# A change to a kernel

A Trainium2 kernel in Tile for eight cores. Each change is traced through the code before it is run; then its result is given, and at the end why.

## The inputs

From the reference program:

~~~python
D_MODEL = 1024
BATCH = 1
SEQ = 512
DEPTH = 1
CONV_DIM = 512
CONV_WIDTH = 31
GLA_HEADS = 4
GLA_DK = 128
GLA_DV = 256
GLA_LOWRANK = 16
GLA_TAU = 16.0
GLA_CHUNK = 64
QK_DIM = GLA_HEADS * GLA_DK
V_DIM = GLA_HEADS * GLA_DV
N_BRANCH = 2
N_GROUPS = 4
EXPERTS_PER_GROUP = 8
N_EXPERTS = N_GROUPS * EXPERTS_PER_GROUP
TOP_K = 2
D_EXPERT = 512
EPS = 1e-6
N_MOD = 6
IN_SIZES = (2 * CONV_DIM, QK_DIM, QK_DIM, V_DIM, V_DIM, GLA_LOWRANK, N_BRANCH * D_MODEL)
IN_DIM = 2 * CONV_DIM + 2 * QK_DIM + 2 * V_DIM + GLA_LOWRANK + N_BRANCH * D_MODEL
kernel_name = "hybrid_conv_gla_hmoe_adaln_block"
_drawn_inputs = setup_float32
def setup_float32(seed: int = 0) -> dict:
    key = jax.random.key(0)
    ks = jax.random.split(key, 32)
    f32 = jnp.float32
    L, D = DEPTH, D_MODEL
    def nrm(k, shape, scale):
        return jax.random.normal(k, shape, f32) * scale
    def gain(k, shape):
        return 1.0 + 0.05 * jax.random.normal(k, shape, f32)
    return {
        "x": jax.random.normal(ks[0], (BATCH, SEQ, D), f32),
        "c": jax.random.normal(ks[1], (BATCH, D), f32),
        "w_ada": nrm(ks[2], (L, D, N_MOD * D), 0.5 * D ** -0.5),
        "b_ada": nrm(ks[3], (L, N_MOD * D), 0.02),
        "g_norm1": gain(ks[4], (L, D)),
        "w_in": nrm(ks[5], (L, D, IN_DIM), D ** -0.5),
        "w_dw": nrm(ks[6], (L, CONV_WIDTH, 1, CONV_DIM), CONV_WIDTH ** -0.5),
        "b_dw": nrm(ks[7], (L, CONV_DIM), 0.02),
        "g_conv_ln": gain(ks[8], (L, CONV_DIM)),
        "b_conv_ln": nrm(ks[9], (L, CONV_DIM), 0.02),
        "w_conv_pw": nrm(ks[10], (L, CONV_DIM, D), CONV_DIM ** -0.5),
        "b_conv_pw": nrm(ks[11], (L, D), 0.02),
        "w_a2": nrm(ks[12], (L, GLA_LOWRANK, QK_DIM), GLA_LOWRANK ** -0.5),
        "b_a2": nrm(ks[13], (L, QK_DIM), 0.02),
        "g_gla_norm": gain(ks[14], (L, V_DIM)),
        "w_gla_o": nrm(ks[15], (L, V_DIM, D), V_DIM ** -0.5),
        "w_out": nrm(ks[16], (L, D, D), D ** -0.5),
        "g_norm2": gain(ks[17], (L, D)),
        "w_router_g": nrm(ks[18], (L, D, N_GROUPS), D ** -0.5),
        "b_router_g": nrm(ks[19], (L, N_GROUPS), 0.01),
        "w_router_e": nrm(ks[20], (L, D, N_EXPERTS), D ** -0.5),
        "b_router_e": nrm(ks[21], (L, N_EXPERTS), 0.01),
        "w1": nrm(ks[22], (L, N_EXPERTS, D, D_EXPERT), D ** -0.5),
        "w3": nrm(ks[23], (L, N_EXPERTS, D, D_EXPERT), D ** -0.5),
        "w2": nrm(ks[24], (L, N_EXPERTS, D_EXPERT, D), D_EXPERT ** -0.5),
        "w_ada_f": nrm(ks[25], (D, 2 * D), 0.5 * D ** -0.5),
        "b_ada_f": nrm(ks[26], (2 * D,), 0.02),
        "g_final": gain(ks[27], (D,)),
    }
def setup_float32(seed=0):
    import zlib
    import numpy as np
    out = dict(_drawn_inputs(seed))
    spreads = {}
    factors = {'b_ada': 3.148,
     'g_norm1': 4.174,
     'b_dw': 8.0,
     'g_conv_ln': 6.823,
     'b_conv_ln': 23.778,
     'b_conv_pw': 23.677,
     'b_a2': 8.0,
     'g_gla_norm': 7.477,
     'g_norm2': 3.353,
     'b_router_g': 8.0,
     'b_router_e': 31.064}
    for name, (base, spread) in spreads.items():
        noise = np.random.default_rng([zlib.crc32(name.encode()), seed]).standard_normal(out[name].shape)
        drawn = base * np.exp(spread * noise) if base else spread * noise
        out[name] = __import__('jax').numpy.asarray(drawn.astype(out[name].dtype))
    for name, factor in factors.items():
        out[name] = (out[name] * factor).astype(out[name].dtype)
    return out
def setup_inputs():
    return {k: jnp.asarray(v).astype(jnp.bfloat16) for k, v in setup_float32(0).items()}
~~~

## The kernel

This version passes the check below. Parts that the changes do not touch are left out, as marked.

~~~python
import numpy as np
import concourse.bass as bass
import concourse.tile as tile
from concourse import mybir
from concourse.replica_groups import CoreAddress, get_dma_mask_from_physical, logical_to_physical_core_id
F32, F16, BF = mybir.dt.float32, mybir.dt.float16, mybir.dt.bfloat16
AF = mybir.ActivationFunctionType
OP = mybir.AluOpType
G8 = [list(range(8))]
ALL = ("core_a", "core_b", "hbm")
D, S, CAP = 1024, 512, 64
EPS = 1e-6
def input_shard_spec():
    return {
        "c": (None, ALL),
        "w_ada": (None, ALL, None),
        "w_ada_f": (ALL, None),
        "w_dw": (None, None, None, ALL),
        "b_dw": (None, ALL),
        "g_conv_ln": (None, ALL),
        "b_conv_ln": (None, ALL),
        "w_conv_pw": (None, None, ALL),
# ... lines 23 to 30 left out
    }
def _pack(cols, dt):
    off, parts, o = {}, [], 0
    for k, v in cols.items():
        off[k] = (o, v.shape[1])
        o += v.shape[1]
        parts.append(v)
    return np.concatenate(parts, 1).astype(dt), off
def _consts():
# ... lines 40 to 52 left out
    a = {
# ... lines 54 to 63 left out
        "pos": np.tile((np.arange(64)[:, None] < np.arange(64)[None, :]) * 1.0, (2, 2)),
        "iota": np.tile(np.arange(1, CAP + 1)[None, :], (128, 1)),
# ... lines 66 to 72 left out
    def __init__(self, eng, tc):
        self._e, self._tc = eng, tc
    def __getattr__(self, n):
        f = getattr(self._e, n)
        def g(*a, **k):
            r = f(*a, **k)
            if hasattr(r, "ins"):
                self._tc.keep_in_program_order(r)
            return r
        return g
def kernel(tc: tile.TileContext, ins: dict, outs: list) -> None:
    nc = tc.nc
    V, A, T, P, SP = (Pin(e, tc) for e in (nc.vector, nc.scalar, nc.tensor, nc.gpsimd, nc.sync))
# ... lines 86 to 100 left out
    ):
        def t(shape, dt, name, tag=None, bufs=1):
            return sb.tile(shape, dt, name=name, tag=tag or name, bufs=bufs)
        def tmp(name, p=128, dt=F32):
            return sb.tile([p, 512], dt, name=name, tag="tmp", bufs=8)
        def ps(shape, dt=F32, name="p"):
            return pp.tile(shape, dt, name=name, tag="ps", bufs=8)
        loads = []
        def after(load, what):
            tc.add_manual_dep(load.ins, what.ins.name, mybir.DependencyInfo(mybir.DependencyClass.Sync, mybir.DependencyReason.DATA), reason="order of exchanges and loads")
        def ld(out_, in_, window=4):
            r_ = SP.dma_start(out=out_, in_=in_)
            if window and len(loads) >= window:
                tc.add_manual_dep(r_.ins, loads[-window].ins.name, mybir.DependencyInfo(mybir.DependencyClass.Sync, mybir.DependencyReason.DATA), reason="paced")
            if window:
                loads.append(r_)
            return r_
        modr = t([32, 512], F32, "modr")
        modr2 = t([96, 512], F32, "modr2")
        lnr = t([16, 512], F16, "lnr")
        oga = t([128, 8, 512], F16, "oga")
        ogr = [oga[:, 4 * i:4 * i + 4].rearrange("p a (b f) -> p (a b) f", b=2) for i in range(2)]
        ogf_ = oga[:].rearrange("p a f -> p (a f)").bitcast(BF)
        yr = [ogf_[:, 0:2048].rearrange("p (r f) -> p r f", r=8), ogf_[:, 2048:4096].rearrange("p (r f) -> p r f", r=8)]
        u2a = t([128, 8, 512], F16, "u2a")
        u2r = u2a[:]
        zall = u2a[:, 0:4].rearrange("p a (b f) -> p (a b) f", b=2)
        fr = [u2a[:, 4 * i:4 * i + 4].rearrange("p a (b f) -> p (a b) f", b=2).bitcast(BF) for i in range(2)]
        mTr = t([128, 8, 64], F16, "mTr")
        cbr = t([128, 8, 4], F32, "cbr")
        shared = [modr, modr2, lnr, oga, u2a, mTr, cbr]
        cA = t(list(cA_.shape), F16, "cA")
        cB = t(list(cB_.shape), F32, "cB")
        cC = t([32, 4], F32, "cC")
        kA = {k: cA[:, o:o + n] for k, (o, n) in oA.items()}
        kB = {k: cB[:, o:o + n] for k, (o, n) in oB.items()}
        ident, ones = kA["ident"], kA["ones"]
        x_sb = t([128, 4, 1024], BF, "x_sb", tag="w1_2")
        csb = t([128, 1], BF, "csb")
# ... lines 140 to 146 left out
        def table(func):
            A.activation(out=dm[:], in_=eps[0:1], func=func)
# ... lines 149 to 156 left out
        def win(c0, n):
            return w_in[0, :, bass.ds(c0, n)].rearrange("(k p) f -> p k f", p=128)
        wqk = t([128, 8, 256], BF, "wqk", tag="w2_1")
        wv = t([128, 8, 256], BF, "wv", tag="w3_1")
        wcr = t([128, 2, 8, 128], BF, "wcr")
# ... lines 162 to 172 left out
        small += [(brr[:, 0:4], ins["b_router_g"][:, :]), (brr[:, 4:36], ins["b_router_e"][:, :])]
        small += [(xo[64 * hf:64 * hf + 64, :].rearrange("p (i f) -> p i f", i=2), ins["x"][0, bass.ds(pid * 64, 64), :].rearrange("p (i h f) -> p i h f", i=2, h=2)[:, :, hf]) for hf in range(2)]
        small = iter(small)
        def little():
            for d_, s_ in [next(small, (None, None))]:
                if d_ is not None:
                    ld(d_, s_, 0)
        ld(cA[:], cAd[:], 0)
        ld(csb[:], ins["c"].rearrange("o (p f) -> (o p) f", p=128), 0)
# ... lines 182 to 188 left out
        P.dma_start(out=vt[8:9, :], in_=ins["g_gla_norm"][:, :])
        P.dma_start(out=vt[9:10, :], in_=ins["b_conv_pw"][:, :])
        for n_, k_ in enumerate(("b_dw", "g_conv_ln", "b_conv_ln")):
            P.dma_start(out=vt[10 + n_:11 + n_, :].rearrange("o (t f) -> o t f", t=2), in_=ins[k_].unsqueeze(1).to_broadcast([1, 2, 64]) if hasattr(ins[k_], "unsqueeze") else ins[k_][:, :].unsqueeze(1).to_broadcast([1, 2, 64]))
        P.dma_start(out=vt[16:32, 0:64], in_=ins["w_dw"][0, 0:31:2, 0, :])
        P.dma_start(out=vt[17:32, 64:128], in_=ins["w_dw"][0, 1:31:2, 0, :])
        cc_cm = tc.collective(replica_groups=G8, shared_outs=[x_[:] for x_ in shared], sems=18)
        cc = cc_cm.__enter__()
        sems = iter(cc.sems)
        def gather(dst, src, pat):
            s = next(sems)
            inc = cc.remote_dma_broadcast_einops(dst, src, remote_sem=s, repeat=pat)
            cc.wait_inc(s, inc, acquire=[dst])
        def a2a(dst, src, pat):
            s = next(sems)
            inc = cc.remote_dma_broadcast_einops(dst, src, remote_sem=s, rearrange=pat)
            cc.wait_inc(s, inc, acquire=[dst])
        wz = ps([128, 512], name="wz")
        def warm(n):
            for _ in range(n):
                T.matmul(wz[:], lhsT=ident, rhs=cA[:, 0:512], start=True, stop=True)
        warm(6)
        th = t([128, 1], F32, "cth")
        A.activation(out=th[:], in_=csb[:], func=AF.Tanh, scale=0.5)
        ch = t([128, 1], F32, "chalf")
        V.tensor_scalar(out=ch[:], in0=csb[:], scalar1=0.5, scalar2=None, op0=OP.mult)
        ca = t([128, 1], F32, "ca")
        V.scalar_tensor_tensor(out=ca[:], in0=th[:], scalar=1.0, in1=ch[:], op0=OP.add, op1=OP.mult)
        ca32 = t([128, 32], F16, "ca32")
        V.tensor_copy(out=ca32[:], in_=ca[:].to_broadcast([128, 32]))
        ARS = AF.Abs_reciprocal_sqrt
        def mod_partial(wt, dst, eng=None):
            pm = ps([128, 512], name="pm")
            for j in range(4):
                last = T.matmul(pm[32 * j:32 * j + 32, :], lhsT=ca32[:], rhs=wt[:, 512 * j:512 * j + 512], start=True, stop=True, tile_position=(0, 32 * j))
            if eng is V:
                V.tensor_copy(out=dst, in_=pm[:])
            else:
                A.copy(out=dst, in_=pm[:])
            return last
# ... lines 229 to 232 left out
        junk2 = t([128, 1024], F16, "junk2")
# ... lines 234 to 236 left out
        def norm(i):
            V.tensor_scalar(out=xn[:, i], in0=x_sb[:, i], scalar1=rsx[:, i:i + 1], scalar2=None, op0=OP.mult)
# ... lines 239 to 265 left out
        A.activation(out=xn[:, 1], in_=x_sb[:, 1], func=AF.Copy, scale=rsx[:, 1:2])
# ... lines 267 to 271 left out
        def transposes(i):
            for k in range(8):
                T.transpose(xT[k // 2][:, k % 2, 128 * i:128 * i + 128], xn[:, i, 128 * k:128 * k + 128], ident)
# ... lines 275 to 278 left out
        A.copy(out=vT[:], in_=pvt[:])
# ... lines 280 to 294 left out
        V.scalar_tensor_tensor(out=A1[:].rearrange("p (j i) -> p j i", j=2), in0=pv[:, 2:4, :], scalar=1.0, in1=g1s.rearrange("p (j i) -> p j i", j=2), op0=OP.add, op1=OP.mult)
        V.tensor_copy(out=sh1[:].rearrange("p (j i) -> p j i", j=2), in_=pv[:, 0:2, :])
        uT = t([128, 8, 512], F16, "uT")
# ... lines 298 to 303 left out
        V.tensor_scalar(out=lgh[:, 0:2], in0=vT[:, 11:13], scalar1=0.5, scalar2=None, op0=OP.mult)
        V.tensor_scalar(out=lgh[:, 2:3], in0=vT[:, 11:12], scalar1=-0.5, scalar2=None, op0=OP.mult)
        V.tensor_scalar(out=gh[:], in0=ggl, scalar1=0.5, scalar2=None, op0=OP.mult)
# ... lines 307 to 312 left out
        wpw = t([128, 8, 128], BF, "wpw")
        wgo = t([128, 8, 128], BF, "wgo")
# ... lines 315 to 320 left out
        def ld1(tile_, w, e):
            src = ins[w][0, e].rearrange("(k p) f -> p k f", p=128)
            k_, f_ = src.shape[1:]
            for j in range(k_):
                for c in range(0, f_, 512):
                    ld(tile_[:, j, c:c + 512], src[:, j, c:c + 512], 7)
# ... lines 327 to 335 left out
        for _ in range(2):
# ... lines 337 to 366 left out
        def projT(w, c0, name, order=range(8), mid=None):
            p_ = ps([128, 512], name=name)
            for n_, k in enumerate(order):
                T.matmul(p_[:], lhsT=w[:, k, c0:c0 + 128], rhs=uT[:, k], start=(n_ == 0), stop=(n_ == 7))
                if n_ == 3 and mid is not None:
                    mid()
            return p_
# ... lines 374 to 380 left out
        A.activation(out=a1[:], in_=pa[:], func=AF.Identity, bias=kA["e16"])
        pg = ps([128, 4, 128], name="pg")
        ls = t([128, 4, 128], F16, "ls")
        def decay_logits():
            for i in range(4):
                T.matmul(pg[:, i], lhsT=a1[:, 128 * i:128 * i + 128], rhs=wa2f[:], start=True, stop=True)
        pc = projT(wcg, 0, "pc", mid=decay_logits)
        A.activation(out=ls[:], in_=pg[:], func=AF.Softplus, scale=-1.0)
        table(AF.Exp)
        sg = tmp("sg", 64)
        A.activation(out=sg[:], in_=pc[64:128, :], func=AF.Tanh, scale=0.5)
        V.scalar_tensor_tensor(out=zp[0:64, 30:542], in0=sg[:], scalar=1.0, in1=pc[0:64, :], op0=OP.add, op1=OP.mult)
        dg = t([128, 16, 64], F16, "dg")
        P.tensor_tensor(out=dg[:], in0=kA["dident"].unsqueeze(1).to_broadcast([128, 16, 64]), in1=vT[:, 16:32].unsqueeze(2).to_broadcast([128, 16, 64]), op=OP.mult)
        P.tensor_copy(out=zp[64:128, 31:543], in_=zp[0:64, 30:542])
        pk = projT(wqk, 128, "pk")
        k16 = t([128, 3, 128], F16, "k16")
        A.copy(out=k16[:], in_=pk.rearrange("p (c i) -> p c i", c=4)[:, 0:3])
# ... lines 399 to 412 left out
        V.tensor_copy(out=bsm[:], in_=pb[:, :, 63:64])
        c2s = (slice(0, 2), slice(2, 4))
        for c2 in c2s:
# ... lines 416 to 418 left out
        A.activation(out=e1[:, 0:2], in_=bc[:, 0:2], func=AF.Exp)
        A.activation(out=e2[:, 0:2], in_=bc[:, 0:2], func=AF.Exp, scale=-1.0)
        A.activation(out=el, in_=prv[:], func=AF.Exp)
        A.activation(out=e1[:, 2:4], in_=bc[:, 2:4], func=AF.Exp)
        A.activation(out=e2[:, 2:4], in_=bc[:, 2:4], func=AF.Exp, scale=-1.0)
        A.activation(out=em[:, 0].unsqueeze(2), in_=bsm[:], func=AF.Exp)
        A.activation(out=em[:, 1].unsqueeze(2), in_=pb[:, :, 127:128], func=AF.Exp)
# ... lines 426 to 433 left out
        for c2 in c2s:
# ... lines 435 to 437 left out
        A.activation(out=zc[:], in_=pz[:], func=AF.Identity, scale=0.5, bias=bdw)
        zq = t([128, 256], BF, "zq")
        A.activation(out=zq[:], in_=zc[:], func=AF.Square)
        V.tensor_tensor(out=klt[:], in0=pkt[:], in1=el, op=OP.mult)
# ... lines 442 to 444 left out
        aT = t([128, 4, 128], F16, "aT")
        V.tensor_tensor(out=aT[:], in0=pat[:], in1=kA["mask"].unsqueeze(1).to_broadcast([128, 4, 128]), op=OP.mult)
# ... lines 447 to 454 left out
        idb = t([128, 128], BF, "idb")
        P.tensor_copy(out=idb[:], in_=ident)
        iotaM = t([128, CAP, 32], F16, "iotaM")
        P.tensor_copy(out=iotaM[:], in_=kA["iota"].unsqueeze(2).to_broadcast([128, CAP, 32]))
# ... lines 459 to 481 left out
        A.copy(out=st[:], in_=pst[:])
        V.tensor_copy(out=u0, in_=pu[:, 0])
# ... lines 484 to 487 left out
        P.tensor_tensor(out=va[:], in0=muv, in1=muv, op=OP.mult)
        P.tensor_tensor(out=va[:], in0=ex2, in1=va[:], op=OP.subtract)
        P.tensor_scalar(out=va[:], in0=va[:], scalar1=0.0, scalar2=EPS, op0=OP.max, op1=OP.add)
        V.tensor_scalar(out=ny[:].bitcast(I32), in0=va[:].bitcast(I32), scalar1=1, scalar2=None, op0=OP.logical_shift_right)
        V.tensor_scalar(out=ny[:].bitcast(I32), in0=ny[:].bitcast(I32), scalar1=-1, scalar2=0x5F3759DF, op0=OP.mult, op1=OP.add)
# ... lines 493 to 497 left out
        P.tensor_tensor(out=y8[:, 4:8], in0=muv, in1=y8[:, 0:4], op=OP.mult)
        A.activation(out=Ts[0], in_=pu[:, 0], func=AF.Copy, scale=emm[:, 1:2])
        V.scalar_tensor_tensor(out=Ss[:, 0], in0=u0, scalar=eml[:, 1:2], in1=pu[:, 1], op0=OP.mult, op1=OP.add)
        A.activation(out=Ts[1], in_=Ss[:, 0], func=AF.Copy, scale=emm[:, 2:3])
        V.scalar_tensor_tensor(out=Ss[:, 1], in0=Ss[:, 0], scalar=eml[:, 2:3], in1=pu2[:], op0=OP.mult, op1=OP.add)
        A.activation(out=Ts[2], in_=Ss[:, 1], func=AF.Copy, scale=emm[:, 3:4])
        pr = projT(wr_, 0, "pr")
        ths = tmp("ths")
        A.activation(out=ths[:], in_=pr[:], func=AF.Tanh, scale=0.5)
        sr = tmp("sr")
        V.scalar_tensor_tensor(out=sr[:], in0=ths[:], scalar=1.0, in1=pr[:], op0=OP.add, op1=OP.mult)
        po = [ps([128, 4, 128], name=f"po{h_}") for h_ in range(2)]
        plm = ps([128, 2, 256], name="plm")
        def po_half(h_):
            hs_ = slice(128 * h_, 128 * h_ + 128)
            for i in range(4):
                if h_ == 1 and i == 2:
                    ln_rows()
                T.matmul(po[h_][:, i], lhsT=v[:, i, hs_], rhs=aT[:, i], start=True, stop=(i == 0))
                if i > 0:
                    T.matmul(po[h_][:, i], lhsT=Ts[i - 1][:, hs_], rhs=qe[:, i], start=False, stop=True)
        def ln_rows():
            for si in range(2):
                for i in range(4):
                    th_ = i // 2
                    T.matmul(plm[64 * th_:64 * th_ + 64, si, 128 * (i % 2):128 * (i % 2) + 128], lhsT=ident[0:8, 4 * si + i:4 * si + i + 1].to_broadcast([8, 64]), rhs=yT[:], start=True, stop=True, tile_position=(0, 64 * th_))
# ... lines 524 to 529 left out
        V.tensor_copy(out=mhl[0:12, :], in_=pvs[0:12, :])
        V.tensor_tensor(out=mhl[32:44, :], in0=pvs[0:12, :], in1=mhl[0:12, :], op=OP.subtract)
# ... lines 532 to 534 left out
        A.copy(out=yT[:], in_=pyT[:])
# ... lines 536 to 539 left out
        A.activation(out=o2[:, 0], in_=po[0].rearrange("p c i -> p (c i)"), func=AF.Square)
        table(ARS)
        A.activation(out=o2[:, 1], in_=po[1].rearrange("p c i -> p (c i)"), func=AF.Square)
        zn = t([128, 256], F16, "zn")
        zb = t([128, 256], F16, "zb")
        V.scalar_tensor_tensor(out=ogf[:], in0=po[0].rearrange("p c i -> p (c i)"), scalar=gh[:], in1=sr[:], op0=OP.mult, op1=OP.mult)
        V.scalar_tensor_tensor(out=zn[:], in0=zc[:], scalar=lgh[:, 0:1], in1=plm[:, 0], op0=OP.mult, op1=OP.mult)
        V.scalar_tensor_tensor(out=zn[:], in0=plm[:, 1], scalar=lgh[:, 2:3], in1=zn[:], op0=OP.mult, op1=OP.add)
# ... lines 548 to 558 left out
        V.tensor_scalar(out=zb[:], in0=zn[:], scalar1=lgh[:, 1:2], scalar2=None, op0=OP.add)
        tz = t([128, 256], F16, "tz")
        A.activation(out=tz[:], in_=zn[:], func=AF.Tanh, bias=lgh[:, 1:2])
# ... lines 562 to 576 left out
        vnames = ["ga1", "sh2", "sc2", "ga2", "shf", "scf"]
        def mod_vec(n, gain=False, late=False):
            vi = vnames.index(n)
            def rows(dst, lhs, rhs):
                for i in range(2):
                    for hf in range(2):
                        T.matmul(dst[64 * hf:64 * hf + 64, 256 * i:256 * i + 256], lhsT=lhs(i), rhs=rhs[:, 256 * hf:256 * hf + 256], start=True, stop=True, tile_position=(0, 64 * hf))
# ... lines 584 to 689 left out
        mx = t([128, 8], F32, "mx")
        V.max(out=mx[:], in_=lemf)
        w2nd = t([128, 1], F32, "w2nd")
        A.activation(out=w2nd[:], in_=mx[:, 0:1], func=AF.Exp, scale=-1.0, bias=mx[:, 1:2])
# ... lines 694 to 698 left out
        em2 = t([128, 32], F32, "em2")
        after(expert_loads[46], V.scalar_tensor_tensor(out=em2[:], in0=top[:, 1], scalar=w2nd[:], in1=top[:, 0], op0=OP.mult, op1=OP.max, accum_out=den[:]))
        comb = t([128, 32], F32, "comb")
        V.reciprocal(out=den[:], in_=den[:])
        V.tensor_scalar(out=comb[:], in0=em2[:], scalar1=den[:], scalar2=gm[:, 3:4], op0=OP.mult, op1=OP.mult)
        a2a(cbr[:], comb[:].rearrange("p (s e) -> p s e", s=8), "R p S e -> S p R e")
        for hf in range(2):
            A.copy(out=g2s[:, hf], in_=pg2[hf][:])
        for f_, _ in evac:
            f_()
        hh = t([128, 2, 512], BF, "hh", tag="qe")
        P.tensor_copy(out=hh[:, 0], in_=h[:])
        P.tensor_tensor(out=hh[:, 1], in0=h[:], in1=hh[:, 0], op=OP.subtract)
        cbf = cbr[:].rearrange("p r e -> p (r e)")
        mk = t([128, 32], F16, "mk")
        V.tensor_scalar(out=mk[:], in0=cbf, scalar1=0.0, scalar2=None, op0=OP.is_gt)
        ppos = ps([128, 32], name="ppos")
        T.matmul(ppos[:], lhsT=kA["pos"][0:64, :], rhs=mk[0:64, :], start=True, stop=False)
        for r in range(1, 8):
            T.matmul(ppos[:, 4 * r:32], lhsT=ones[0:64, :], rhs=mk[0:64, 0:32 - 4 * r], start=False, stop=(r == 7))
        posm = t([128, 32], F16, "posm")
        V.scalar_tensor_tensor(out=posm[:], in0=ppos[:], scalar=1.0, in1=mk[:], op0=OP.add, op1=OP.mult)
        Pm = t([128, CAP, 32], F16, "Pm", tag="uT")
        for rg in (slice(0, 8), slice(8, 16), slice(16, 24), slice(24, 32)):
            V.tensor_tensor(out=Pm[:, :, rg], in0=iotaM[:, :, rg], in1=posm[:, rg].unsqueeze(1).to_broadcast([128, CAP, 8]), op=OP.is_equal)
        c16r = t([128, 32], F16, "c16r")
        V.tensor_copy(out=c16r[:], in_=cbf)
        Pw = t([128, 32, CAP], F16, "Pw", tag="iotaM")
        Pr = Pm[:].rearrange("p s (r e) -> p r e s", r=8)
        pcn = ps([1, 32], name="pcn")
        T.matmul(pcn[:], lhsT=ones[0:64, 0:1], rhs=mk[0:64, :], start=True, stop=True)
        evac[1][1]()
        cn4 = t([1, 4], F32, "cn4")
        cni = t([1, 5], mybir.dt.int32, "cni")
        V.tensor_reduce(out=cn4[:], in_=pcn[:].rearrange("p (r e) -> p e r", r=8), axis=mybir.AxisListType.X, op=OP.add)
        V.tensor_reduce(out=cni[:, 4:5], in_=cn4[:], axis=mybir.AxisListType.X, op=OP.max)
        V.tensor_copy(out=cni[:, 0:4], in_=cn4[:])
        P.tensor_tensor(out=Pw[:], in0=Pm[:].rearrange("p s c -> p c s"), in1=c16r[:].unsqueeze(2).to_broadcast([128, 32, CAP]), op=OP.mult)
        Pwr = Pw[:].rearrange("p (r q j) s -> p r q (j s)", r=8, q=2)
        xg = t([128, 8, 256], F16, "xg", tag="wcr")
        kcol = lambda hf, q: 4 * (q // 2) + 2 * hf + q % 2
        for q in range(4):
            px = [ps([128, 256], name=f"px{hf}") for hf in range(2)]
            for r in range(8):
                for hf in range(2):
                    T.matmul(px[hf][:], lhsT=u2r[64 * hf:64 * hf + 64, r, 128 * q:128 * q + 128], rhs=Pr[64 * hf:64 * hf + 64, r], start=(r == 0), stop=(r == 7), tile_position=(64 * hf, 0))
            V.tensor_copy(out=xg[:, kcol(0, q)], in_=px[0][:])
            A.copy(out=xg[:, kcol(1, q)], in_=px[1][:])
        hid = t([128, 4, 4, 64], F16, "hid", tag="v")
        ye = t([128, 2, 2, 512], BF, "ye")
        PT = t([128, 2, 8, 64], F16, "PT", tag="dg")
        def up(e):
            ph = ps([128, 2, 4, 64], name="ph")
            for a_, wt in ((0, w1t[e]), (1, w3t[e])):
                for f in range(4):
                    for k in (0, 2, 1, 3, 4, 6, 5, 7):
                        T.matmul(ph[:, a_, f], lhsT=wt[:, k, 128 * f:128 * f + 128], rhs=xg[:, k, 64 * e:64 * e + 64], start=(k == 0), stop=(k == 7))
            tt = tmp("tt")[:, 0:256].rearrange("p (f s) -> p f s", f=4)
            sl = tmp("sl")[:, 0:256].rearrange("p (f s) -> p f s", f=4)
            A.activation(out=tt, in_=ph[:, 0], func=AF.Tanh, scale=0.5)
            V.scalar_tensor_tensor(out=sl, in0=tt, scalar=1.0, in1=ph[:, 0], op0=OP.add, op1=OP.mult)
            V.scalar_tensor_tensor(out=hid[:, e], in0=sl, scalar=0.5, in1=ph[:, 1], op0=OP.mult, op1=OP.mult)
        def overflow():
            with tc.If(most > CAP):
                inside = V.memset(ypx[:], 0.0)
                after(inside, last_down)
                with tc.For_i(0, 4, 1) as e:
                    mine = nc.values_load(cni[0:1, bass.ds(e, 1)], min_val=0, max_val=512)
                    with tc.If(mine > CAP):
                        for w_, n_ in ((w1t[0], "w1"), (w3t[0], "w3"), (w2t[0], "w2")):
                            src = ins[n_][0, bass.ds(e, 1)].rearrange("o (k p) f -> p (o k) f", p=128)
                            k_ = src.shape[1]
                            for j in range(0, k_, k_ // 4):
                                SP.dma_start(out=w_[:, j:j + k_ // 4], in_=src[:, j:j + k_ // 4])
                        pe8 = tmp("pe8")[:, 0:8].unsqueeze(2)
                        ce8 = tmp("ce8")[:, 0:8].unsqueeze(2)
                        V.tensor_copy(out=pe8, in_=posm[:].rearrange("p (r e) -> p r e", r=8)[:, :, bass.ds(e, 1)])
                        V.tensor_copy(out=ce8, in_=c16r[:].rearrange("p (r e) -> p r e", r=8)[:, :, bass.ds(e, 1)])
                        with tc.For_i(CAP, mine, CAP):
                            one_pass(pe8, ce8)
            return inside
        def one_pass(pe8, ce8):
            V.tensor_scalar(out=pe8, in0=pe8, scalar1=float(-CAP), scalar2=None, op0=OP.add)
            banks = [ps([128, 512], name=f"ob{i}") for i in range(3)]
            turn = [0]
            def bank(p, dt=F32):
                turn[0] += 1
                bk = banks[turn[0] % 3]
                return (bk[:] if dt is F32 else bk[:].bitcast(dt))[0:p]
# ... lines 788 to 801 left out
            V.tensor_copy(out=xe, in_=pxt)
            pho = [bank(64) for i in range(2)]
            for i, wt in enumerate((w1t[0], w3t[0])):
                for k in range(8):
                    T.matmul(pho[i], lhsT=xe[:, k], rhs=wt[:, k, :], start=(k == 0), stop=(k == 7))
            tt, sl = tmp("tto", 64), tmp("slo", 64)
            A.activation(out=tt[:], in_=pho[0], func=AF.Tanh, scale=0.5)
            V.scalar_tensor_tensor(out=sl[:], in0=tt[:], scalar=1.0, in1=pho[0], op0=OP.add, op1=OP.mult)
            hs_ = tt[:].bitcast(F16)[:, 0:512]
            V.scalar_tensor_tensor(out=hs_, in0=sl[:], scalar=0.5, in1=pho[1], op0=OP.mult, op1=OP.mult)
            pht = bank(128, F16)[:, 0:256].rearrange("p (k s) -> p k s", k=4)
            for f in range(4):
                T.transpose(pht[:, f], hs_[:, 128 * f:128 * f + 128], ident[0:64, 0:64])
            hT = xe[:, 0:4]
            V.tensor_copy(out=hT, in_=pht)
            yo = xs.bitcast(BF).rearrange("p h f -> p (h f)")
            for hf in range(2):
                pyo = bank(64)
                for f in range(4):
                    T.matmul(pyo, lhsT=hT[:, f], rhs=w2t[0][:, f, 512 * hf:512 * hf + 512], start=(f == 0), stop=(f == 3))
                V.tensor_tensor(out=yo[:, 512 * hf:512 * hf + 512], in0=pyo, in1=g2s[0:64, hf], op=OP.mult)
            pwt = bank(64, F16)[:, 0:512].rearrange("p (k s) -> p k s", k=8)
            for r in range(8):
                T.transpose(pwt[:, r], ow[0:64, r], ident[0:64, 0:64])
            wT = oh[0:64]
            V.tensor_copy(out=wT, in_=pwt)
            for r in range(8):
                pso = bank(128)
                for hf in range(2):
                    T.matmul(pso[64 * hf:64 * hf + 64], lhsT=wT[:, r], rhs=yo.rearrange("p (c h f) -> p c h f", c=2, h=2)[:, :, hf], start=True, stop=True, tile_position=(0, 64 * hf))
                V.tensor_tensor(out=ypx[:, r], in0=ypx[:, r], in1=pso, op=OP.add)
        cols = (slice(0, 256), slice(256, 512))
        def down(q, c):
            pe_ = ps([128, 512], name="pye")
            for f in range(4):
                for j in range(2):
                    e = 2 * q + j
                    r_ = T.matmul(pe_[64 * j:64 * j + 64], lhsT=hid[:, e, f], rhs=w2t[e][:, f, 512 * c:512 * c + 512], start=(f == 0), stop=(f == 3), tile_position=(0, 64 * j))
            V.tensor_tensor(out=ye[:, q, c], in0=pe_[:], in1=g2s[:, c], op=OP.mult)
            return r_
        up(0)
        most = nc.values_load(cni[:, 4:5], min_val=0, max_val=512)
        up(1)
        up(2)
        ppt = [ps([128, 2, 4, 64], F16, name=f"ppt{i}") for i in range(2)]
        for q in range(2):
            for r in range(8):
                p0 = 64 * (r % 2)
                T.transpose(ppt[r % 2][:, q, r // 2], Pwr[p0:p0 + 64, r, q], ident[p0:p0 + 64, p0:p0 + 64], tile_position=(p0, 0))
        for i in range(2):
            (V.tensor_copy, A.copy)[i](out=PT[:, :, i::2], in_=ppt[i][:])
        up(3)
        down(0, 0)
        down(0, 1)
        last_down = down(1, 0)
        h2 = t([128, 512], F32, "h2", tag="ke")
        yall = t([128, 4096], BF, "yall", tag="uT")
        ypt = [yall[:, 2048 * c:2048 * c + 2048].rearrange("p (r f) -> p r f", r=8) for c in range(2)]
        ypx = t([128, 8, 512], BF, "ypx", tag="w1_1")
        P.memset(ypx[:, 0, 0:1], 0.0)
        inside = overflow()
        def scatter(dst, c, s_, qs=(0, 1)):
            for q in qs:
                for hf in range(2):
                    r_ = T.matmul(dst[64 * hf:64 * hf + 64], lhsT=PT[:, q, s_], rhs=ye[:, q, c, 256 * hf:256 * hf + 256], start=(q == 0), stop=(q == 1), tile_position=(0, 64 * hf))
            return r_
        for c in range(2):
            ahead = [ps([128, 256], name="pys") for _ in range(4)]
            for s_ in range(4):
                scatter(ahead[s_], c, s_, (0,))
            for s_ in range(8):
                if s_ == 4 and c == 0:
                    down(1, 1)
                py_ = ahead[s_] if s_ < 4 else ps([128, 256], name="pys")
                scatter(py_, c, s_, (1,) if s_ < 4 else (0, 1))
                (A.copy, V.tensor_copy)[s_ % 2 == 0](out=ypt[c][:, s_], in_=py_[:])
            with tc.If(most > CAP):
                V.tensor_tensor(out=ypt[c], in0=ypt[c], in1=ypx[:, :, cols[c]], op=OP.add)
            a2a(yr[c], ypt[c], "R p S f -> S p R f")
        sqf = t([128, 2], F32, "sqf")
        prf = ps([128, 1], name="prf")
        pyts = [ps([128, 512], name=f"pyt{c2}")[:, 0:cols[c2].stop - cols[c2].start] for c2 in range(2)]
        for c2, cs in enumerate(cols):
            for i in range(2):
                T.matmul(pyts[c2], lhsT=idb[:], rhs=hh[:, i, cs], start=(i == 0), stop=False)
        table(ARS)
        for c2, cs in enumerate(cols):
            pyt = pyts[c2]
            for r in range(8):
                T.matmul(pyt, lhsT=idb[:], rhs=yr[c2][:, r], start=False, stop=(r == 7))
            A.activation(out=junk2[:, cs], in_=pyt, func=AF.Square, accum_out=sqf[:, c2:c2 + 1])
            V.tensor_tensor(out=h2[:, cs], in0=pyt, in1=vecs["scf"][:, cs], op=OP.mult)
        for c2 in range(2):
            T.matmul(prf[:], lhsT=kB["pair"], rhs=sqf[:, c2:c2 + 1], start=(c2 == 0), stop=(c2 == 1))
        rsf = t([128, 1], F32, "rsf")
        A.activation(out=rsf[:], in_=prf[:], func=ARS, scale=1.0 / D, bias=eps[:])
        fins = []
        for c2 in range(2):
            cs = slice(256 * c2, 256 * c2 + 256)
            fin = fr[c2][:, 0]
            V.scalar_tensor_tensor(out=fin, in0=h2[:, cs], scalar=rsf[:], in1=vecs["shf"][:, cs], op0=OP.mult, op1=OP.add)
            fins.append(fin)
        fsem = [next(sems) for _ in range(4)]
        for arm in tc.SwitchCoreId([mybir.EngineType.Pool], n=128):
            me = arm.logical % 8
            phys = [logical_to_physical_core_id(arm.logical - me + r, arm.node_id_4) for r in range(8)]
            root = CoreAddress.from_physical(phys[0])
            masks = [get_dma_mask_from_physical(phys[r], phys[0]) for r in range(1, 8)]
            for n_ in range(4):
                c2, hp = n_ // 2, slice(64 * (n_ % 2), 64 * (n_ % 2) + 64)
                if me:
                    cc.remote_dma(fr[c2][hp, me], fins[c2][hp], remote_sem=fsem[n_], pid=root.pnc, routing_id=root.rid, dma_engine_mask=masks[me - 1])
                else:
                    cc.wait_inc(fsem[n_], sum(bin(m_).count("1") for m_ in masks), acquire=[fr[c2][hp, 1:8]])
        o3 = out[0].rearrange("(r p) f -> p r f", p=64)
        for c2, r0 in ((0, 0), (0, 1), (1, 0)):
# ... lines 918 to 922 left out
~~~

## The check

Each version is built for the chip and then run in the instruction-level simulator with its race detector on. The run must end, and the outputs must be finite and agree with the reference within bounds. A version can fail by a data race, a semaphore race, a deadlock, NaN or inf, wrong values, a read of memory that it has not written, or a refusal by the build. The simulator fills memory that was never written with NaN and refuses most reads of bytes that still belong to an earlier tile. Tile gives a tile its slot at its first write; tiles of one tag take their slots in the order in which the code first writes them, while other ready work may be reordered; a deadlock over slots is found when the kernel is built.

## Change 1, to the kernel above

~~~diff
--- before.py
+++ after.py
@@ -121,14 +121,16 @@
         oga = t([128, 8, 512], F16, "oga")
         ogr = [oga[:, 4 * i:4 * i + 4].rearrange("p a (b f) -> p (a b) f", b=2) for i in range(2)]
         ogf_ = oga[:].rearrange("p a f -> p (a f)").bitcast(BF)
-        yr = [ogf_[:, 0:2048].rearrange("p (r f) -> p r f", r=8), ogf_[:, 2048:4096].rearrange("p (r f) -> p r f", r=8)]
+        yr = [ogf_[:, 1024 * c:1024 * c + 1024].rearrange("p (r f) -> p r f", r=8) for c in range(2)]
+        yr2 = ogf_[:, 2048:4096].rearrange("p (r f) -> p r f", r=8)
         u2a = t([128, 8, 512], F16, "u2a")
         u2r = u2a[:]
         zall = u2a[:, 0:4].rearrange("p a (b f) -> p (a b) f", b=2)
         fr = [u2a[:, 4 * i:4 * i + 4].rearrange("p a (b f) -> p (a b) f", b=2).bitcast(BF) for i in range(2)]
         mTr = t([128, 8, 64], F16, "mTr")
         cbr = t([128, 8, 4], F32, "cbr")
-        shared = [modr, modr2, lnr, oga, u2a, mTr, cbr]
+        flr = t([1, 8, 4], F32, "flr")
+        shared = [flr, modr, modr2, lnr, oga, u2a, mTr, cbr]
         cA = t(list(cA_.shape), F16, "cA")
         cB = t(list(cB_.shape), F32, "cB")
         cC = t([32, 4], F32, "cC")
@@ -192,7 +194,7 @@
             P.dma_start(out=vt[10 + n_:11 + n_, :].rearrange("o (t f) -> o t f", t=2), in_=ins[k_].unsqueeze(1).to_broadcast([1, 2, 64]) if hasattr(ins[k_], "unsqueeze") else ins[k_][:, :].unsqueeze(1).to_broadcast([1, 2, 64]))
         P.dma_start(out=vt[16:32, 0:64], in_=ins["w_dw"][0, 0:31:2, 0, :])
         P.dma_start(out=vt[17:32, 64:128], in_=ins["w_dw"][0, 1:31:2, 0, :])
-        cc_cm = tc.collective(replica_groups=G8, shared_outs=[x_[:] for x_ in shared], sems=18)
+        cc_cm = tc.collective(replica_groups=G8, shared_outs=[x_[:] for x_ in shared], sems=20)
         cc = cc_cm.__enter__()
         sems = iter(cc.sems)
         def gather(dst, src, pat):
@@ -706,6 +708,17 @@
             A.copy(out=g2s[:, hf], in_=pg2[hf][:])
         for f_, _ in evac:
             f_()
+        anyo = t([64, 8], F16, "anyo")
+        ano = t([64, 8], F32, "ano")
+        V.tensor_reduce(out=ano[:], in_=comb[0:64].rearrange("p (s e) -> p s e", s=8), axis=mybir.AxisListType.X, op=OP.max)
+        V.tensor_scalar(out=anyo[:], in0=ano[:], scalar1=0.0, scalar2=None, op0=OP.is_gt)
+        pco = ps([64, 16], name="pco")
+        T.matmul(pco[:, 0:8], lhsT=kA["pos"][0:64, 0:64], rhs=anyo[:], start=True, stop=True)
+        T.matmul(pco[0:1, 8:16], lhsT=ones[0:64, 0:1], rhs=anyo[:], start=True, stop=True)
+        cpo = t([64, 8], F16, "cpo")
+        V.scalar_tensor_tensor(out=cpo[:], in0=pco[:, 0:8], scalar=1.0, in1=anyo[:], op0=OP.add, op1=OP.mult)
+        co = t([64, 8, 64], F16, "co", tag="aT")
+        V.tensor_tensor(out=co[:, :, 0:32], in0=kA["iota"][0:64, 0:32].unsqueeze(1).to_broadcast([64, 8, 32]), in1=cpo[:].unsqueeze(2).to_broadcast([64, 8, 32]), op=OP.is_equal)
         hh = t([128, 2, 512], BF, "hh", tag="qe")
         P.tensor_copy(out=hh[:, 0], in_=h[:])
         P.tensor_tensor(out=hh[:, 1], in0=h[:], in1=hh[:, 0], op=OP.subtract)
@@ -716,6 +729,14 @@
         T.matmul(ppos[:], lhsT=kA["pos"][0:64, :], rhs=mk[0:64, :], start=True, stop=False)
         for r in range(1, 8):
             T.matmul(ppos[:, 4 * r:32], lhsT=ones[0:64, :], rhs=mk[0:64, 0:32 - 4 * r], start=False, stop=(r == 7))
+        pcn = ps([1, 32], name="pcn")
+        T.matmul(pcn[:], lhsT=ones[0:64, 0:1], rhs=mk[0:64, :], start=True, stop=True)
+        pot = ps([128, 8, 64], name="pot")
+        for r in range(8):
+            for cq in range(4):
+                T.matmul(pot[32 * cq:32 * cq + 32, r], lhsT=co[:, r, 0:32], rhs=ident[0:64, 0:64], start=True, stop=True, tile_position=(0, 32 * cq))
+        ohT = t([128, 8, 64], F16, "ohT", tag="wgo")
+        A.copy(out=ohT[:], in_=pot[:])
         posm = t([128, 32], F16, "posm")
         V.scalar_tensor_tensor(out=posm[:], in0=ppos[:], scalar=1.0, in1=mk[:], op0=OP.add, op1=OP.mult)
         Pm = t([128, CAP, 32], F16, "Pm", tag="uT")
@@ -725,14 +746,18 @@
         V.tensor_copy(out=c16r[:], in_=cbf)
         Pw = t([128, 32, CAP], F16, "Pw", tag="iotaM")
         Pr = Pm[:].rearrange("p s (r e) -> p r e s", r=8)
-        pcn = ps([1, 32], name="pcn")
-        T.matmul(pcn[:], lhsT=ones[0:64, 0:1], rhs=mk[0:64, :], start=True, stop=True)
         evac[1][1]()
         cn4 = t([1, 4], F32, "cn4")
         cni = t([1, 5], mybir.dt.int32, "cni")
         V.tensor_reduce(out=cn4[:], in_=pcn[:].rearrange("p (r e) -> p e r", r=8), axis=mybir.AxisListType.X, op=OP.add)
         V.tensor_reduce(out=cni[:, 4:5], in_=cn4[:], axis=mybir.AxisListType.X, op=OP.max)
         V.tensor_copy(out=cni[:, 0:4], in_=cn4[:])
+        anyr = t([128, 8], F16, "anyr")
+        V.tensor_reduce(out=anyr[:], in_=mk[:].rearrange("p (r e) -> p r e", r=8), axis=mybir.AxisListType.X, op=OP.max)
+        fl = t([1, 4], F32, "fl")
+        V.memset(fl[:], 0.0)
+        V.tensor_reduce(out=fl[:, 0:1], in_=pco[0:1, 8:16], axis=mybir.AxisListType.X, op=OP.max)
+        gather(flr[:], fl[:], "R p f -> S p R f")
         P.tensor_tensor(out=Pw[:], in0=Pm[:].rearrange("p s c -> p c s"), in1=c16r[:].unsqueeze(2).to_broadcast([128, 32, CAP]), op=OP.mult)
         Pwr = Pw[:].rearrange("p (r q j) s -> p r q (j s)", r=8, q=2)
         xg = t([128, 8, 256], F16, "xg", tag="wcr")
@@ -746,7 +771,7 @@
             A.copy(out=xg[:, kcol(1, q)], in_=px[1][:])
         hid = t([128, 4, 4, 64], F16, "hid", tag="v")
         ye = t([128, 2, 2, 512], BF, "ye")
-        PT = t([128, 2, 8, 64], F16, "PT", tag="dg")
+        PT = t([128, 2, 8, 32], F16, "PT", tag="dg")
         def up(e):
             ph = ps([128, 2, 4, 64], name="ph")
             for a_, wt in ((0, w1t[e]), (1, w3t[e])):
@@ -820,16 +845,21 @@
                 for f in range(4):
                     T.matmul(pyo, lhsT=hT[:, f], rhs=w2t[0][:, f, 512 * hf:512 * hf + 512], start=(f == 0), stop=(f == 3))
                 V.tensor_tensor(out=yo[:, 512 * hf:512 * hf + 512], in0=pyo, in1=g2s[0:64, hf], op=OP.mult)
-            pwt = bank(64, F16)[:, 0:512].rearrange("p (k s) -> p k s", k=8)
-            for r in range(8):
-                T.transpose(pwt[:, r], ow[0:64, r], ident[0:64, 0:64])
-            wT = oh[0:64]
-            V.tensor_copy(out=wT, in_=pwt)
-            for r in range(8):
-                pso = bank(128)
-                for hf in range(2):
-                    T.matmul(pso[64 * hf:64 * hf + 64], lhsT=wT[:, r], rhs=yo.rearrange("p (c h f) -> p c h f", c=2, h=2)[:, :, hf], start=True, stop=True, tile_position=(0, 64 * hf))
-                V.tensor_tensor(out=ypx[:, r], in0=ypx[:, r], in1=pso, op=OP.add)
+            wT = oh[0:64].rearrange("p r s -> p (r s)")[:, 0:256].rearrange("p (r s) -> p r s", r=8)
+            cx = tmp("cx", 64, F16)[:, 0:256].rearrange("p (r s) -> p r s", r=8)
+            with tc.For_i(0, 2, 1) as ip:
+                V.tensor_copy(out=cx.unsqueeze(1), in_=C[0:64, bass.ds(ip, 1)])
+                pwt = bank(64)[:, 0:256].rearrange("p (r s) -> p r s", r=8)
+                for r in range(8):
+                    T.matmul(pwt[:, r], lhsT=ow[0:64, r], rhs=cx[:, r], start=True, stop=True)
+                V.tensor_copy(out=wT, in_=pwt)
+                yoq = yo.rearrange("p (c q f) -> p q c f", c=2, q=4)
+                for r in range(8):
+                    pso = bank(128)[:, 0:256].rearrange("p (c f) -> p c f", c=2)
+                    for cq in range(4):
+                        T.matmul(pso[32 * cq:32 * cq + 32], lhsT=wT[:, r], rhs=yoq[:, cq], start=True, stop=True, tile_position=(0, 32 * cq))
+                    yx = ypx[:, bass.ds(ip, 1), r]
+                    V.tensor_tensor(out=yx, in0=yx, in1=pso.rearrange("p c f -> p (c f)").unsqueeze(1), op=OP.add)
         cols = (slice(0, 256), slice(256, 512))
         def down(q, c):
             pe_ = ps([128, 512], name="pye")
@@ -842,12 +872,22 @@
         up(0)
         most = nc.values_load(cni[:, 4:5], min_val=0, max_val=512)
         up(1)
+        pairs = None
+        pcp = ps([128, 8], name="pcp")
+        T.matmul(pcp[:], lhsT=kA["pos"][0:64, :], rhs=anyr[0:64, :], start=True, stop=True)
+        cpos = t([128, 8], F16, "cpos")
+        V.scalar_tensor_tensor(out=cpos[:], in0=pcp[:], scalar=1.0, in1=anyr[:], op0=OP.add, op1=OP.mult)
+        C = t([128, 2, 8, 32], F16, "C", tag="wpw")
+        V.tensor_tensor(out=C[:], in0=kA["iota"].rearrange("p (i c) -> p i c", i=2).unsqueeze(2).to_broadcast([128, 2, 8, 32]), in1=cpos[:].unsqueeze(1).unsqueeze(3).to_broadcast([128, 2, 8, 32]), op=OP.is_equal)
+        cnp = t([1, 1], mybir.dt.int32, "cnp")
+        V.tensor_reduce(out=cnp[:], in_=flr[:].rearrange("p r f -> p (r f)"), axis=mybir.AxisListType.X, op=OP.max)
+        pairs = nc.values_load(cnp[:, 0:1], min_val=0, max_val=64)
         up(2)
-        ppt = [ps([128, 2, 4, 64], F16, name=f"ppt{i}") for i in range(2)]
+        ppt = [ps([128, 2, 4, 32], name=f"ppt{i}") for i in range(2)]
         for q in range(2):
             for r in range(8):
                 p0 = 64 * (r % 2)
-                T.transpose(ppt[r % 2][:, q, r // 2], Pwr[p0:p0 + 64, r, q], ident[p0:p0 + 64, p0:p0 + 64], tile_position=(p0, 0))
+                T.matmul(ppt[r % 2][:, q, r // 2], lhsT=Pwr[p0:p0 + 64, r, q], rhs=C[p0:p0 + 64, 0, r], start=True, stop=True, tile_position=(p0, 0))
         for i in range(2):
             (V.tensor_copy, A.copy)[i](out=PT[:, :, i::2], in_=ppt[i][:])
         up(3)
@@ -855,29 +895,65 @@
         down(0, 1)
         last_down = down(1, 0)
         h2 = t([128, 512], F32, "h2", tag="ke")
-        yall = t([128, 4096], BF, "yall", tag="uT")
-        ypt = [yall[:, 2048 * c:2048 * c + 2048].rearrange("p (r f) -> p r f", r=8) for c in range(2)]
-        ypx = t([128, 8, 512], BF, "ypx", tag="w1_1")
-        P.memset(ypx[:, 0, 0:1], 0.0)
+        yall = t([128, 2048], BF, "yall", tag="uT")
+        ypt = [yall[:, 1024 * c:1024 * c + 1024].rearrange("p (r f) -> p r f", r=8) for c in range(2)]
+        ypx = t([128, 2, 8, 256], BF, "ypx", tag="w1_1")
+        P.memset(ypx[:, 0, 0, 0:1], 0.0)
         inside = overflow()
         def scatter(dst, c, s_, qs=(0, 1)):
             for q in qs:
-                for hf in range(2):
-                    r_ = T.matmul(dst[64 * hf:64 * hf + 64], lhsT=PT[:, q, s_], rhs=ye[:, q, c, 256 * hf:256 * hf + 256], start=(q == 0), stop=(q == 1), tile_position=(0, 64 * hf))
-            return r_
+                for cq in range(4):
+                    T.matmul(dst[32 * cq:32 * cq + 32], lhsT=PT[:, q, s_], rhs=ye[:, q, c, 128 * cq:128 * cq + 128], start=(q == 0), stop=(q == 1), tile_position=(0, 32 * cq))
         for c in range(2):
-            ahead = [ps([128, 256], name="pys") for _ in range(4)]
+            ahead = [ps([128, 128], name="pys") for _ in range(4)]
             for s_ in range(4):
                 scatter(ahead[s_], c, s_, (0,))
             for s_ in range(8):
                 if s_ == 4 and c == 0:
                     down(1, 1)
-                py_ = ahead[s_] if s_ < 4 else ps([128, 256], name="pys")
+                py_ = ahead[s_] if s_ < 4 else ps([128, 128], name="pys")
                 scatter(py_, c, s_, (1,) if s_ < 4 else (0, 1))
                 (A.copy, V.tensor_copy)[s_ % 2 == 0](out=ypt[c][:, s_], in_=py_[:])
             with tc.If(most > CAP):
-                V.tensor_tensor(out=ypt[c], in0=ypt[c], in1=ypx[:, :, cols[c]], op=OP.add)
+                V.tensor_tensor(out=ypt[c], in0=ypt[c], in1=ypx[:, 0, :, 128 * c:128 * c + 128], op=OP.add)
             a2a(yr[c], ypt[c], "R p S f -> S p R f")
+        ypt2 = t([128, 8, 256], BF, "ypt2", tag="wcr")
+        P.memset(ypt2[:, 0, 0:1], 0.0)
+        with tc.If(pairs > 32):
+            b2 = [ps([128, 512], name=f"b2{i}") for i in range(2)]
+            with tc.For_i(0, 8, 1) as r:
+                pwx = tmp("pwx", 64, F16)[:, 0:256].rearrange("p (e s) -> p e s", e=4)
+                cx = tmp("cx2", 64, F16)[:, 0:32]
+                V.tensor_copy(out=pwx, in_=Pw[0:64].rearrange("p (r e) s -> p r e s", r=8)[:, bass.ds(r, 1)].rearrange("p r e s -> p (r e) s"))
+                V.tensor_copy(out=cx.unsqueeze(1), in_=C[0:64, 1, bass.ds(r, 1)])
+                for q in range(2):
+                    T.matmul(b2[0][:, 32 * q:32 * q + 32], lhsT=pwx[:, 2 * q:2 * q + 2], rhs=cx, start=True, stop=True)
+                px2 = tmp("px2", dt=F16)[:, 0:64]
+                V.tensor_copy(out=px2, in_=b2[0][:, 0:64])
+                yp2 = b2[1][:, 0:256].rearrange("p (c f) -> p c f", c=2)
+                for q in range(2):
+                    for cq in range(4):
+                        T.matmul(yp2[32 * cq:32 * cq + 32], lhsT=px2[:, 32 * q:32 * q + 32], rhs=ye[:, q, :, 128 * cq:128 * cq + 128], start=(q == 0), stop=(q == 1), tile_position=(0, 32 * cq))
+                V.tensor_copy(out=ypt2[:, bass.ds(r, 1)], in_=b2[1][:, 0:256].unsqueeze(1))
+            with tc.If(most > CAP):
+                V.tensor_tensor(out=ypt2[:], in0=ypt2[:], in1=ypx[:, 1], op=OP.add)
+            a2a(yr2, ypt2[:], "R p S f -> S p R f")
+            V.tensor_tensor(out=co[:, :, 32:64], in0=kA["iota"][0:64, 32:64].unsqueeze(1).to_broadcast([64, 8, 32]), in1=cpo[:].unsqueeze(2).to_broadcast([64, 8, 32]), op=OP.is_equal)
+            sum2 = tmp("sum2")
+            V.memset(sum2[:], 0.0)
+            with tc.For_i(0, 8, 1) as r:
+                cx = tmp("cx3", 64, F16)[:, 0:128].rearrange("p (q s) -> p q s", q=4)
+                V.tensor_copy(out=cx, in_=co[:, bass.ds(r, 1), 32:64].to_broadcast([64, 4, 32]))
+                T.matmul(b2[0][:, 0:64], lhsT=cx.rearrange("p q s -> p (q s)"), rhs=ident[0:64, 0:64], start=True, stop=True)
+                o2_ = tmp("o2_", dt=F16)[:, 0:64]
+                V.tensor_copy(out=o2_, in_=b2[0][:, 0:64])
+                y2_ = tmp("y2_", dt=BF)[:, 0:256]
+                V.tensor_copy(out=y2_.unsqueeze(1), in_=yr2[:, bass.ds(r, 1)])
+                s2_ = b2[1][:].rearrange("p (c h f) -> p h c f", c=2, h=2)
+                for cq in range(4):
+                    T.matmul(s2_[64 * (cq // 2):64 * (cq // 2) + 64, cq % 2], lhsT=o2_[32 * cq:32 * cq + 32], rhs=y2_[32 * cq:32 * cq + 32].rearrange("p (c f) -> p c f", c=2), start=True, stop=True, tile_position=(32 * cq, 64 * (cq // 2)))
+                V.tensor_tensor(out=sum2[:], in0=sum2[:], in1=b2[1][:], op=OP.add)
+            V.tensor_tensor(out=hh[:, 1], in0=hh[:, 1], in1=sum2[:], op=OP.add)
         sqf = t([128, 2], F32, "sqf")
         prf = ps([128, 1], name="prf")
         pyts = [ps([128, 512], name=f"pyt{c2}")[:, 0:cols[c2].stop - cols[c2].start] for c2 in range(2)]
@@ -888,7 +964,9 @@
         for c2, cs in enumerate(cols):
             pyt = pyts[c2]
             for r in range(8):
-                T.matmul(pyt, lhsT=idb[:], rhs=yr[c2][:, r], start=False, stop=(r == 7))
+                for cq in range(4):
+                    hf, f0 = cq // 2, 128 * (cq % 2)
+                    T.matmul(pyt[64 * hf:64 * hf + 64, f0:f0 + 128], lhsT=ohT[32 * cq:32 * cq + 32, r], rhs=yr[c2][32 * cq:32 * cq + 32, r], start=False, stop=(r == 7 and cq % 2 == 1), tile_position=(32 * cq, 64 * hf))
             A.activation(out=junk2[:, cs], in_=pyt, func=AF.Square, accum_out=sqf[:, c2:c2 + 1])
             V.tensor_tensor(out=h2[:, cs], in0=pyt, in1=vecs["scf"][:, cs], op=OP.mult)
         for c2 in range(2):
~~~

### Trace

1. The diff in order.
- `yr` becomes two [128,8,128] views and `yr2` is [128,8,256] over `oga`; new shared `flr` [1,8,4].
- `sems` goes 18 to 20.
- New `ano`, `anyo`, `pco`, `cpo`, `co` (tag aT).
- `pcn` moves up; new `pot` (bank) and `ohT` (tag wgo).
- New `anyr`, `fl`, and a gather into `flr`.
- `PT` shrinks to [128,2,8,32].
- `one_pass` scatters through `C` into a `ypx` with a leading dim of 2.
- New `pcp`, `cpos`, `C` (tag wpw), `cnp`, `pairs`.
- `ppt` becomes F32, filled by matmuls.
- `yall` and `scatter` are narrowed; `ypt2` (tag wcr) and the `If(pairs > 32)` block are new.
- The final accumulation into `pyts` is split into four K=32 matmuls per r.

2. Views and exchanges. `oga` as bf16 has 4096 columns: `yr[0]` is 0:1024, `yr[1]` is 1024:2048, `yr2` is 2048:4096, so they are disjoint. `ypt[c]` is [128,8,128], which matches `yr[c]`. `sems=20` covers the two new `next(sems)` calls, one in `gather(flr...)` and one in `a2a(yr2...)`. Each has its own semaphore, so no wait can be met by another exchange's increments.

3. Could cores disagree on `If(pairs > 32)` and leave an `a2a` without a partner? `fl[:, 0:1]` is the maximum over destinations of `pco[0:1, 8:16]`, the count of own tokens with any choice at that destination. `fl` is zeroed first, `gather` spreads it, and `cnp` takes the maximum over all 32 values. Every core receives the same eight rows, so every core takes the same arm.

4. The pair ranks. `anyo` is [64,8] per destination; `pos` is strict, so `cpo` is rank+1 for a chosen token and 0 otherwise. `co[:, :, 0:32]` compares against iota 1..32. On the receiver, `anyr` reduces `mk` per source r over the same choices, so `cpos` gives the same ranks. For p0=64, `pos[0:64, :]` yields 128 output rows and `anyr` has 128 rows, so `C[64:128]` exists. Sender and receiver agree.

5. `pco` has two one-shot groups in one bank: `[:,0:8]` and `[0:1,8:16]`, both `start=True`. The second clears has_written bits but not data, and neither group accumulates. Disjoint columns keep both results.

6. `pot` is 8*64*4 = 2048 B, exactly one bank. Its four matmuls use `tile_position=(0, 32 * cq)`: one row tile and different column tiles. `ohT[32cq+c, r, token]` is therefore the transposed one-hot, replicated for each cq. All 128 rows are written before `A.copy`.

7. `PT`. For q=0, r=0: lhsT `Pwr[0:64,0,0]` is [64,128], rhs `C[0:64,0,0]` is [64,32], out [128,32] in `ppt[0]`. r=1 uses row tile 64 and writes `ppt[1]`, another bank. r=7 goes to `ppt[1][:,q,3]`. Row tiles stay in separate banks here. `PT[:, :, i::2]` then receives [128,2,4,32], which matches.

8. Slots. `C` is 1024 B in the 2048 B `wpw` slot, `co` 1024 B in aT, `ohT` 1024 B in wgo, and `ypt2` 4096 B in wcr. `ypt2` follows `xg`, whose printed last reader is `up(3)`. Its first write is the `P.memset` before the `If`, so the slot is taken outside it. In the ps tag, `pco`, `ppos`, `pcn` and `pot` are released by V or A reads that stand before the `px` copies, so no printed release waits on a later bank. The unseen lines of `one_pass` do not settle more than this.

9. `scatter`: `PT[:, q, s_]` is [128,32], rhs is `ye[:, q, c, 128*cq:+128]`, output is quadrant cq, position (0, 32*cq). The K=128 row tile is common, and each quadrant has its own start at q=0. For `ahead` the q=0 matmul starts and q=1 adds later in the same bank; no other `start` enters that bank. The sums hold. `down(1, 1)` comes at s_=4 of c=0, and q=1 for s_=0..3 reads `ye[:, 1, 0]`, written by `down(1, 0)`. For c=1 `ye[:, 1, 1]` is already written.

10. The final accumulation: `T.matmul(pyt[64 * hf:64 * hf + 64, f0:f0 + 128], lhsT=ohT[32 * cq:32 * cq + 32, r], rhs=yr[c2][32 * cq:32 * cq + 32, r], start=False, ..., tile_position=(32 * cq, 64 * hf))`. By hand for r=0:
- cq=0: row tile 0, partitions 0..63, columns 0..127.
- cq=1: row tile 32, partitions 0..63, columns 128..255.
- cq=2: row tile 64, partitions 64..127, columns 0..127.
- cq=3: row tile 96, partitions 64..127, columns 128..255.

Values are sound: the `idb` matmuls with `start` cover all 256 columns and set the bits, so every later matmul adds, and `ohT` puts each pair row on its token.

11. Are these four writes ordered? They target one bank, since `pyts[c2]` is a single ps tile. cq=0 and cq=1 share even the quadrants 0 and 1, from row tiles 0 and 32. The Trainium skill's PSUM page states that different row tiles cannot access the same bank at the same time, that software must order them, and that two TensorE writes from different row tiles of one tiling mode into one bank × quadrant raise PSUM_COLLISION. Its TensorE page says matmuls in distinct row groups run concurrently, starting about 4 ns apart. Each streams 128 columns, so they overlap. Is there a wait between them? All four are adjacent on T, and `Pin` keeps program order only. Queue order for two TensorE instructions does not cover different row tiles, and no other engine stands between cq=0 and cq=1. Before the change this loop was one K=128 `idb` matmul per r in a single row tile, so the hazard is new. It repeats for r=0..7 and both c2, outside any `If`.

12. Remaining place: in the `If(pairs > 32)` block the `s2_` matmuls also write `b2[1]` from row tiles 0, 32, 64 and 96. It is the same conflict, conditional on the count. `sum2` is zeroed before use, and `hh[:, 1]` is read by `idb` only after the block.

13. Weighing. Ranks, shapes, semaphores and the branch agreement close. The `pyt` accumulation runs on every core and every schedule, with adjacent writes from different row tiles to one bank × quadrant and nothing ordering them. The second site needs more than 32 pairs. The forecast is a PSUM bank conflict, reported as a race. The doubt left is whether the checker models row-tile concurrency.

Verdict before the run: it fails with a data race (chance of passing: 24 in 100).

### Result

The version failed with a data race.

~~~text
concourse.bass_interp.WorkerRaceCondition: Worker process crashed during simulation: 2 (exit code 1), 4 (exit code 1), 5 (exit code 1), 7 (exit code 1), 8 (exit code 1)
Worker 2 raised bass_rust.PsumBankConflict: PSUM bank conflict (core 1): PE WRITE(pyt0_2044) and the earlier PE WRITE(pyt0_2044) both use PSUM bank 7, partitions 0-31, and nothing orders them: the earlier instruction is PE instruction #1889 and engine PE is only synchronized with PE instructions through #1879. PSUM collision: two Tensor Engine matmuls from different row tiles (stationary operands at SBUF partitions 0 and 32, tiling mode 32x64) write the same PSUM bank quadrant (partitions 0-63 and 0-63) without ordering. The PE array runs different row tiles of one tiling mode concurrently; on [cut]
Prior Instruction I-2051 :  PE Matmult wait:S[DMAHOSTGEN3_88]>=48 out=[dt.float32@pyt0_2044_set:[[512, 64], [1, 128]]] in=[dt.bfloat16@oga_107_set:[[4096, 32], [1, 128]], dt.float16@ohT_1125_set:[[512, 32], [1, 64]]] start_tensor_calc=False stop_tensor_calc=False tile_size=(32, 64) tile_position=(0, 0) ldweights=False  layer=timed_kernel
Current Instruction I-2052 :  PE Matmult out=[dt.float32@pyt0_2044_set+128:[[512, 64], [1, 128]]] in=[dt.bfloat16@oga_107_set+131072:[[4096, 32], [1, 128]], dt.float16@ohT_1125_set+16384:[[512, 32], [1, 64]]] start_tensor_calc=False stop_tensor_calc=False tile_size=(32, 64) tile_position=(32, 0) ldweights=False  layer=timed_kernel
Prior Instruction Traceback:
File "kernel.py", line 969, in kernel
T.matmul(pyt[64 * hf:64 * hf + 64, f0:f0 + 128], lhsT=ohT[32 * cq:32 * cq + 32, r], rhs=yr[c2][32 * cq:32 * cq + 32, r], start=False, stop=(r == 7 and cq % 2 == 1), tile_position=(32 * cq, 64 * hf))
File "kernel.py", line 78, in g
r = f(*a, **k)
~~~

## Why change 1 failed

Another version passed the same check. Against the failing version:

~~~diff
--- before.py
+++ after.py
@@ -920,7 +920,7 @@
         ypt2 = t([128, 8, 256], BF, "ypt2", tag="wcr")
         P.memset(ypt2[:, 0, 0:1], 0.0)
         with tc.If(pairs > 32):
-            b2 = [ps([128, 512], name=f"b2{i}") for i in range(2)]
+            b2 = [ps([128, 512], name=f"b2{i}") for i in range(3)]
             with tc.For_i(0, 8, 1) as r:
                 pwx = tmp("pwx", 64, F16)[:, 0:256].rearrange("p (e s) -> p e s", e=4)
                 cx = tmp("cx2", 64, F16)[:, 0:32]
@@ -949,28 +949,32 @@
                 V.tensor_copy(out=o2_, in_=b2[0][:, 0:64])
                 y2_ = tmp("y2_", dt=BF)[:, 0:256]
                 V.tensor_copy(out=y2_.unsqueeze(1), in_=yr2[:, bass.ds(r, 1)])
-                s2_ = b2[1][:].rearrange("p (c h f) -> p h c f", c=2, h=2)
                 for cq in range(4):
-                    T.matmul(s2_[64 * (cq // 2):64 * (cq // 2) + 64, cq % 2], lhsT=o2_[32 * cq:32 * cq + 32], rhs=y2_[32 * cq:32 * cq + 32].rearrange("p (c f) -> p c f", c=2), start=True, stop=True, tile_position=(32 * cq, 64 * (cq // 2)))
-                V.tensor_tensor(out=sum2[:], in0=sum2[:], in1=b2[1][:], op=OP.add)
+                    hf, b = cq // 2, cq % 2
+                    T.matmul(b2[1 + b][64 * hf:64 * hf + 64, 0:256], lhsT=o2_[32 * cq:32 * cq + 32], rhs=y2_[32 * cq:32 * cq + 32], start=True, stop=True, tile_position=(32 * cq, 64 * hf))
+                for b in range(2):
+                    s2_ = sum2[:].rearrange("p (c b f) -> p c b f", c=2, b=2)[:, :, b]
+                    V.tensor_tensor(out=s2_, in0=s2_, in1=b2[1 + b][:, 0:256].rearrange("p (c f) -> p c f", c=2), op=OP.add)
             V.tensor_tensor(out=hh[:, 1], in0=hh[:, 1], in1=sum2[:], op=OP.add)
-        sqf = t([128, 2], F32, "sqf")
+        sqf = t([128, 4], F32, "sqf")
         prf = ps([128, 1], name="prf")
-        pyts = [ps([128, 512], name=f"pyt{c2}")[:, 0:cols[c2].stop - cols[c2].start] for c2 in range(2)]
-        for c2, cs in enumerate(cols):
-            for i in range(2):
-                T.matmul(pyts[c2], lhsT=idb[:], rhs=hh[:, i, cs], start=(i == 0), stop=False)
+        pyts = [[ps([128, 512], name=f"pyt{c2}{b}")[:, 0:128] for b in range(2)] for c2 in range(2)]
+        part = lambda c2, b: slice(256 * c2 + 128 * b, 256 * c2 + 128 * b + 128)
+        for c2 in range(2):
+            for b in range(2):
+                for i in range(2):
+                    T.matmul(pyts[c2][b], lhsT=idb[:], rhs=hh[:, i, part(c2, b)], start=(i == 0), stop=False)
         table(ARS)
-        for c2, cs in enumerate(cols):
-            pyt = pyts[c2]
+        for c2 in range(2):
             for r in range(8):
                 for cq in range(4):
-                    hf, f0 = cq // 2, 128 * (cq % 2)
-                    T.matmul(pyt[64 * hf:64 * hf + 64, f0:f0 + 128], lhsT=ohT[32 * cq:32 * cq + 32, r], rhs=yr[c2][32 * cq:32 * cq + 32, r], start=False, stop=(r == 7 and cq % 2 == 1), tile_position=(32 * cq, 64 * hf))
-            A.activation(out=junk2[:, cs], in_=pyt, func=AF.Square, accum_out=sqf[:, c2:c2 + 1])
-            V.tensor_tensor(out=h2[:, cs], in0=pyt, in1=vecs["scf"][:, cs], op=OP.mult)
-        for c2 in range(2):
-            T.matmul(prf[:], lhsT=kB["pair"], rhs=sqf[:, c2:c2 + 1], start=(c2 == 0), stop=(c2 == 1))
+                    hf, b = cq // 2, cq % 2
+                    T.matmul(pyts[c2][b][64 * hf:64 * hf + 64], lhsT=ohT[32 * cq:32 * cq + 32, r], rhs=yr[c2][32 * cq:32 * cq + 32, r], start=False, stop=(r == 7), tile_position=(32 * cq, 64 * hf))
+            for b in range(2):
+                A.activation(out=junk2[:, part(c2, b)], in_=pyts[c2][b], func=AF.Square, accum_out=sqf[:, 2 * c2 + b:2 * c2 + b + 1])
+                V.tensor_tensor(out=h2[:, part(c2, b)], in0=pyts[c2][b], in1=vecs["scf"][:, part(c2, b)], op=OP.mult)
+        for n_ in range(4):
+            T.matmul(prf[:], lhsT=kB["pair"], rhs=sqf[:, n_:n_ + 1], start=(n_ == 0), stop=(n_ == 3))
         rsf = t([128, 1], F32, "rsf")
         A.activation(out=rsf[:], in_=prf[:], func=ARS, scale=1.0 / D, bias=eps[:])
         fins = []
~~~

The fault is in the final accumulation: `T.matmul(pyt[64 * hf:64 * hf + 64, f0:f0 + 128], lhsT=ohT[32 * cq:32 * cq + 32, r], ..., tile_position=(32 * cq, 64 * hf))`. For r=0, cq=0 runs in row tile 0 and writes partitions 0-63, columns 0-127. cq=1 runs in row tile 32 and writes the same partitions, columns 128-255, of the same bank, because `f0` only moves the columns inside one `pyt` tile. The message names this pair, I-2051 and I-2052: PSUM bank 7, tile positions (0, 0) and (32, 0). The two are neighbours on the tensor engine, and queue order does not order different row tiles. cq=2 and cq=3 repeat it on partitions 64-127.

The deciding rule is stated by the message and by the Trainium skill's PSUM page. Disjoint columns do not help.

The passing version makes `pyts` two tiles per c2 and writes `pyts[c2][b]` with `b = cq % 2`. Row tiles 0 and 64 then share a bank but in different quadrants, and so do 32 and 96. That cures the reported same-quadrant conflict. Whether row tiles on different quadrants of one bank are free on a chip is less settled: the vendor guide on that page says different row tiles may not share a bank, while the measured collision is per bank × quadrant.

A chip would be harmed: that page measures error 1004 at four or more fp32 columns per matmul, and here there are 128.

The trace in hindsight. The forecast was right. Steps 10 and 11 decided it: row tiles 0 and 32 on partitions 0..63 of one bank, with only program order between them.

Step 11 is right that all four writes target one bank, and step 12 is right that the `s2_` matmuls write `b2[1]` from row tiles 0, 32, 64 and 96. By bank and quadrant, the colliding pairs at both sites are cq 0 with 1 and cq 2 with 3.

The second site is in the failing version; the passing version removes it with a third `b2` bank. The message does not name it.

The message settles the doubt in step 13: the checker does model row-tile concurrency. Step 8 left `one_pass` partly unseen; the verdict did not rest on it.

To carry over. When a K=128 matmul is split into K=32 pieces at different row tile positions, check that no two pieces from different row tiles write the same PSUM bank and quadrant with nothing ordering them; other columns of the bank and program order do not separate them.
